# Row sums over the last axis, scaled by a constant multiplier

A Trainium2 kernel in Tile, and a series of changes to it. Each change is traced through the code, then its result is given.

The kernel flattens `x` to 16384 rows of 1024 values, and each of the 128 partitions sums 128 of them into columns of `res`, scaled by `mul`. Seven blocks of 16 rows per partition are loaded by the Sync queue into three rotating buffers; the Vector engine reduces and scales them, with the Scalar engine taking half of the seventh. The last block arrives in `pieces` split between Scalar and Vector, and its final row goes through `end` in two parts that `first` and `final` sum. Hand-written semaphores order the engines and the transfers: one per load, `dve_done` and `act_done` for compute, and one per store that Sync awaits at the end. `start_loads_at_entry` moves the leading loads that have no wait into the entry block.

## The reference

~~~python
import numpy as np
def setup_inputs():
    batch, seq, dim = 32, 512, 1024
    return {
        "x": np.random.randn(batch, seq, dim).astype(np.float32),
        "multiplier": 0.5,
    }
def reference(x: np.ndarray, multiplier: float) -> np.ndarray:
    return (np.sum(x, axis=-1) * multiplier).astype(np.float32)
import numpy as _np_drawn
_drawn = setup_inputs
def setup_inputs():
    _np_drawn.random.seed(59236596)
    return _drawn()
~~~

## The kernel

This version passes the check below.

~~~python
from contextlib import ExitStack
import concourse.bass as bass
import concourse.tile as tile
from concourse import mybir
from concourse._compat import with_exitstack
@with_exitstack
def kernel_body(
    ctx: ExitStack,
    tc: tile.TileContext,
    x: bass.AP,
    multiplier: float,
    out: bass.AP,
):
    nc = tc.nc
    tc.close()
    tc.compile()
    nc.switch_body("work")
    P = nc.NUM_PARTITIONS
    fp32 = mybir.dt.float32
    ADD = mybir.AluOpType.add
    x_flat = x.flatten_outer_dims()
    N, D = x_flat.shape
    rows = N // P
    out_flat = out.rearrange("b s -> (b s)")
    mul = float(multiplier)
    B = 16
    n_blocks = rows // B
    assert N == P * rows and rows == n_blocks * B
    own = rows - B
    x_rows = x_flat[0 : P * own, :].rearrange("(p c) d -> p c d", p=P)
    x_last = x_flat[P * own : N, :].rearrange("(p c) d -> p c d", p=P)
    out_rows = out_flat[0 : P * own].rearrange("(p c) -> p c", p=P)
    out_last = out_flat[P * own : N].rearrange("(p c) -> p c", p=P)
    def sbuf(name, *shape):
        return ctx.enter_context(nc.sbuf_tensor(name, list(shape), fp32)).ap()
    bufs = 3
    buf = [sbuf(f"xb{i}", P, B, D) for i in range(bufs)]
    sums = sbuf("sums", P, rows)
    res = sbuf("res", P, rows)
    cut = 608
    at = 640
    end = sbuf("end", P, at + D - cut)
    def sem(name):
        return nc.alloc_semaphore(name=name)
    dve_done = sem("dve_done")
    act_done = sem("act_done")
    counts = {"dve": 0, "act": 0}
    def marks(i, engine):
        s = dve_done if engine == "dve" else act_done
        i.then_inc(s, 1)
        counts[engine] += 1
        return counts[engine]
    def load(name, dst, src, free=None):
        landed = sem(name)
        i = nc.sync.dma_start(out=dst, in_=src)
        if free is not None:
            i.wait_op(dve_done, free, "sem-ge")
        i.then_inc(landed, 16)
        return landed
    def act_row(t, r, col):
        return nc.scalar.activation(
            out=t[:, r, :],
            in_=t[:, r, :],
            func=mybir.ActivationFunctionType.Copy,
            scale=mul,
            accum_out=res[:, col : col + 1],
        )
    def dve_sum(row, dst, scale):
        mid = row.shape[-1] // 2
        return nc.vector.tensor_tensor_reduce(
            out=row[:, 0:mid],
            in0=row[:, 0:mid],
            in1=row[:, mid:],
            scale=scale,
            scalar=0.0,
            op0=ADD,
            op1=ADD,
            accum_out=dst,
        )
    marks(nc.vector.memset(end[:, at - 2 : at], 0.0), "dve")
    freed = []
    for b in range(n_blocks - 1):
        c0 = b * B
        t = buf[b % bufs]
        landed = load(
            f"landed{b}",
            t,
            x_rows[:, c0 : c0 + B, :],
            freed[b - bufs] if b >= bufs else None,
        )
        h = B if b < n_blocks - 2 else B // 2
        nc.vector.wait_ge(landed, 16)
        done = marks(
            nc.vector.reduce_sum(
                out=sums[:, c0 : c0 + h], in_=t[:, 0:h, :], axis=mybir.AxisListType.X
            ),
            "dve",
        )
        freed.append(done)
        scaled = nc.vector.tensor_single_scalar(
            out=res[:, c0 : c0 + h],
            in_=sums[:, c0 : c0 + h],
            scalar=mul,
            op=mybir.AluOpType.mult,
        )
        scaled.wait_op(dve_done, done, "sem-ge")
        early_dve = marks(scaled, "dve")
        if h < B:
            nc.scalar.wait_ge(landed, 16)
            for r in range(h, B):
                i = act_row(t, r, c0 + r)
            early_act = marks(i, "act")
    c0 = (n_blocks - 1) * B
    t = buf[(n_blocks - 1) % bufs]
    nc.sync.wait_ge(dve_done, freed[n_blocks - 1 - bufs])
    pieces = [(0, 8), (8, 13), (13, 15)]
    landed = [
        load(f"landed_p{k}", t[:, lo:hi, :], x_last[:, lo:hi, :])
        for k, (lo, hi) in enumerate(pieces)
    ]
    landed_end = [
        load(f"landed_e{k}", end[:, to : to + hi - lo], x_last[:, B - 1, lo:hi])
        for k, (to, lo, hi) in enumerate(((0, 0, cut), (at, cut, D)))
    ]
    nc.sync.wait_ge(dve_done, early_dve)
    early = nc.sync.dma_start(out=out_rows, in_=res[:, 0:own])
    early.wait_op(act_done, early_act, "sem-ge")
    early_stored = sem("early_stored")
    early.then_inc(early_stored, 16)
    on_act = {4, 5, 6, 7, 11, 12, 14}
    for k, (lo, hi) in enumerate(pieces):
        on = [r for r in range(lo, hi) if r in on_act]
        nc.scalar.wait_ge(landed[k], 16)
        for r in on:
            i = act_row(t, r, c0 + r)
        late_act = marks(i, "act") if k == len(pieces) - 1 else None
        on = [r for r in range(lo, hi) if r not in on_act]
        nc.vector.wait_ge(landed[k], 16)
        for r in on:
            dve_sum(t[:, r, :], res[:, c0 + r : c0 + r + 1], mul)
    nc.vector.wait_ge(landed_end[0], 16)
    first = dve_sum(end[:, 0:cut], end[:, at - 1 : at], 1.0)
    first.then_inc(landed_end[1], 1)
    final = dve_sum(end[:, at - 2 :], res[:, rows - 1 : rows], mul)
    final.wait_op(landed_end[1], 17, "sem-ge")
    done = marks(final, "dve")
    nc.sync.wait_ge(act_done, late_act)
    store = nc.sync.dma_start(out=out_last, in_=res[:, own:])
    store.wait_op(dve_done, done, "sem-ge")
    stored = sem("stored")
    store.then_inc(stored, 16)
    nc.sync.wait_ge(early_stored, 16)
    nc.sync.wait_ge(stored, 16)
    def start_loads_at_entry(nc_):
        entry, *rest = nc_.main_func.blocks
        is_sp = lambda i: i.engine == mybir.EngineType.SP
        is_load = lambda i: type(i).__name__ == "InstDMACopy"
        for block in rest:
            body = list(block.instructions)
            own = [i for i in body if is_sp(i)]
            if not any(is_load(i) for i in own):
                continue
            lead = []
            for i in own:
                if not is_load(i) or i.sync_info.on_wait:
                    break
                lead.append(i)
            names = {i.name for i in lead}
            block.instructions = [i for i in body if i.name not in names]
            head = list(entry.instructions)
            at = next(
                k for k, i in enumerate(head) if is_sp(i) and type(i).__name__ == "InstDrain"
            )
            entry.instructions = head[:at] + lead + head[at:]
            return
    nc.at_finalize(start_loads_at_entry)
_INS = ['x', 'multiplier']
_OUTS = [((32, 512), 'float32')]
_NUMBERS = {'multiplier': 0.5}
def kernel(**inputs):
    import numpy as _np
    import concourse.bacc as _bacc
    import concourse.tile as _tile
    from concourse import mybir as _mybir
    from concourse.bass_utils import run_bass_kernel_spmd as _run
    nc = _bacc.Bacc("TRN2", target_bir_lowering=False, num_devices=1)
    arrays, args = {}, []
    for name in _INS:
        if name in _NUMBERS:
            args.append(_NUMBERS[name])
            continue
        a = _np.ascontiguousarray(inputs[name])
        if a.dtype.kind in "iu":
            a = a.astype(_np.int64)
        arrays[f"in_{name}_dram"] = a
        args.append(nc.dram_tensor(f"in_{name}_dram", a.shape, _mybir.dt.from_np(a.dtype), kind="ExternalInput").ap())
    for i, (shape, dtype) in enumerate(_OUTS):
        dt = _mybir.dt.from_np(_np.dtype(dtype))
        args.append(nc.dram_tensor(f"out_{i}_dram", shape, dt, kind="ExternalOutput").ap())
    with _tile.TileContext(nc) as tc:
        kernel_body(tc, *args)
    r = _run(nc, [arrays], core_ids=[0])
    got = tuple(r.results[0][f"out_{i}_dram"] for i in range(len(_OUTS)))
    return got[0]
~~~

## The check

Each version is built for the chip and then run in the instruction-level simulator with its race detector on. The run must end, and the outputs must be finite and agree with the reference within bounds. A version can fail by a data race (a PSUM bank conflict among them), a semaphore race, a deadlock, NaN or inf, wrong values, a read of memory that it has not written, or a refusal by the build. The simulator fills memory that was never written with NaN and refuses most reads of bytes that still belong to an earlier tile. Tile gives a tile its slot at its first write; tiles of one tag take their slots in the order in which the code first writes them, while other ready work may be reordered; a deadlock over slots is found when the kernel is built.

## Change 1, to the kernel above

~~~diff
--- before.py
+++ after.py
@@ -27,10 +27,15 @@
     n_blocks = rows // B
     assert N == P * rows and rows == n_blocks * B
     own = rows - B
+    L = 4
+    tail = B - L
+    lead0 = P * (own + tail)
     x_rows = x_flat[0 : P * own, :].rearrange("(p c) d -> p c d", p=P)
-    x_last = x_flat[P * own : N, :].rearrange("(p c) d -> p c d", p=P)
+    x_last = x_flat[P * own : lead0, :].rearrange("(p c) d -> p c d", p=P)
+    x_lead = x_flat[lead0:N, :].rearrange("(p c) d -> p c d", p=P)
     out_rows = out_flat[0 : P * own].rearrange("(p c) -> p c", p=P)
-    out_last = out_flat[P * own : N].rearrange("(p c) -> p c", p=P)
+    out_last = out_flat[P * own : lead0].rearrange("(p c) -> p c", p=P)
+    out_lead = out_flat[lead0:N].rearrange("(p c) -> p c", p=P)
     def sbuf(name, *shape):
         return ctx.enter_context(nc.sbuf_tensor(name, list(shape), fp32)).ap()
     bufs = 3
@@ -40,6 +45,8 @@
     cut = 608
     at = 640
     end = sbuf("end", P, at + D - cut)
+    lead = buf[2]
+    lead_res = sbuf("lead_res", P, L)
     def sem(name):
         return nc.alloc_semaphore(name=name)
     dve_done = sem("dve_done")
@@ -50,20 +57,20 @@
         i.then_inc(s, 1)
         counts[engine] += 1
         return counts[engine]
-    def load(name, dst, src, free=None):
+    def load(name, dst, src, free=None, on=None):
         landed = sem(name)
         i = nc.sync.dma_start(out=dst, in_=src)
         if free is not None:
-            i.wait_op(dve_done, free, "sem-ge")
+            i.wait_op(dve_done if on is None else on, free, "sem-ge")
         i.then_inc(landed, 16)
         return landed
-    def act_row(t, r, col):
+    def act_row(t, r, dst):
         return nc.scalar.activation(
             out=t[:, r, :],
             in_=t[:, r, :],
             func=mybir.ActivationFunctionType.Copy,
             scale=mul,
-            accum_out=res[:, col : col + 1],
+            accum_out=dst,
         )
     def dve_sum(row, dst, scale):
         mid = row.shape[-1] // 2
@@ -79,6 +86,7 @@
         )
     marks(nc.vector.memset(end[:, at - 2 : at], 0.0), "dve")
     freed = []
+    lead_landed = load("lead_landed", lead[:, 0:L, :], x_lead)
     for b in range(n_blocks - 1):
         c0 = b * B
         t = buf[b % bufs]
@@ -86,9 +94,15 @@
             f"landed{b}",
             t,
             x_rows[:, c0 : c0 + B, :],
-            freed[b - bufs] if b >= bufs else None,
+            freed[b - bufs] if b >= bufs else lead_act if b == 2 else None,
+            act_done if b == 2 else None,
         )
         h = B if b < n_blocks - 2 else B // 2
+        if b == 0:
+            nc.scalar.wait_ge(lead_landed, 16)
+            for r in range(L):
+                i = act_row(lead, r, lead_res[:, r : r + 1])
+            lead_act = marks(i, "act")
         nc.vector.wait_ge(landed, 16)
         done = marks(
             nc.vector.reduce_sum(
@@ -108,18 +122,18 @@
         if h < B:
             nc.scalar.wait_ge(landed, 16)
             for r in range(h, B):
-                i = act_row(t, r, c0 + r)
+                i = act_row(t, r, res[:, c0 + r : c0 + r + 1])
             early_act = marks(i, "act")
     c0 = (n_blocks - 1) * B
     t = buf[(n_blocks - 1) % bufs]
     nc.sync.wait_ge(dve_done, freed[n_blocks - 1 - bufs])
-    pieces = [(0, 8), (8, 13), (13, 15)]
+    pieces = [(0, 5), (5, 9), (9, 11)]
     landed = [
         load(f"landed_p{k}", t[:, lo:hi, :], x_last[:, lo:hi, :])
         for k, (lo, hi) in enumerate(pieces)
     ]
     landed_end = [
-        load(f"landed_e{k}", end[:, to : to + hi - lo], x_last[:, B - 1, lo:hi])
+        load(f"landed_e{k}", end[:, to : to + hi - lo], x_last[:, tail - 1, lo:hi])
         for k, (to, lo, hi) in enumerate(((0, 0, cut), (at, cut, D)))
     ]
     nc.sync.wait_ge(dve_done, early_dve)
@@ -127,12 +141,16 @@
     early.wait_op(act_done, early_act, "sem-ge")
     early_stored = sem("early_stored")
     early.then_inc(early_stored, 16)
-    on_act = {4, 5, 6, 7, 11, 12, 14}
+    lead_store = nc.sync.dma_start(out=out_lead, in_=lead_res)
+    lead_store.wait_op(act_done, lead_act, "sem-ge")
+    lead_stored = sem("lead_stored")
+    lead_store.then_inc(lead_stored, 16)
+    on_act = {3, 4, 7, 8, 10}
     for k, (lo, hi) in enumerate(pieces):
         on = [r for r in range(lo, hi) if r in on_act]
         nc.scalar.wait_ge(landed[k], 16)
         for r in on:
-            i = act_row(t, r, c0 + r)
+            i = act_row(t, r, res[:, c0 + r : c0 + r + 1])
         late_act = marks(i, "act") if k == len(pieces) - 1 else None
         on = [r for r in range(lo, hi) if r not in on_act]
         nc.vector.wait_ge(landed[k], 16)
@@ -141,15 +159,16 @@
     nc.vector.wait_ge(landed_end[0], 16)
     first = dve_sum(end[:, 0:cut], end[:, at - 1 : at], 1.0)
     first.then_inc(landed_end[1], 1)
-    final = dve_sum(end[:, at - 2 :], res[:, rows - 1 : rows], mul)
+    final = dve_sum(end[:, at - 2 :], res[:, own + tail - 1 : own + tail], mul)
     final.wait_op(landed_end[1], 17, "sem-ge")
     done = marks(final, "dve")
     nc.sync.wait_ge(act_done, late_act)
-    store = nc.sync.dma_start(out=out_last, in_=res[:, own:])
+    store = nc.sync.dma_start(out=out_last, in_=res[:, own : own + tail])
     store.wait_op(dve_done, done, "sem-ge")
     stored = sem("stored")
     store.then_inc(stored, 16)
     nc.sync.wait_ge(early_stored, 16)
+    nc.sync.wait_ge(lead_stored, 16)
     nc.sync.wait_ge(stored, 16)
     def start_loads_at_entry(nc_):
         entry, *rest = nc_.main_func.blocks
~~~

The change moves the last four row groups to the front, loading them into `buf[2]`, summing them on the Scalar engine into `lead_res`, and storing that separately. Two things are to be checked: whether block 2's load into `buf[2]` starts only after every access to `lead` there has finished, and whether `pieces`, `landed_end` and `x_lead` together cover each row past `own` once.

`lead` is `buf[2]`. It is accessed by the `lead_landed` load and by four `act_row` calls that rewrite rows 0 to 3 in place after `nc.scalar.wait_ge(lead_landed, 16)`. `lead_act = marks(i, "act")` puts the first `act_done` increment on the fourth call. The Trainium skill's PSUM page states that the ScalarE queue is strict FIFO and that an engine instruction's increment fires on completion, so `act_done` at 1 means the load and all four rows are finished. At `b == 2` the load into `buf[2]` waits for exactly that value. `lead_landed` is issued with no wait, so no circle forms.

With `own` 112 and `tail` 12, `x_last` holds 12 rows per partition and `x_lead` the remaining 4. `pieces` load rows 0 to 10 and `landed_end` loads row 11. The sums of rows 0 to 10 go to columns 112 to 122, and `final` writes column 123, which together are the slice `store` reads. `late_act`, now 3, sits on row 10, the last Scalar row. `lead_store` reads `lead_res` after `act_done` reaches 1. Every row is loaded, summed and stored once.

Verdict: it passes the check.

Result: the version passed the check.

## Change 2, to the kernel above

~~~diff
--- before.py
+++ after.py
@@ -27,10 +27,11 @@
     n_blocks = rows // B
     assert N == P * rows and rows == n_blocks * B
     own = rows - B
-    x_rows = x_flat[0 : P * own, :].rearrange("(p c) d -> p c d", p=P)
-    x_last = x_flat[P * own : N, :].rearrange("(p c) d -> p c d", p=P)
-    out_rows = out_flat[0 : P * own].rearrange("(p c) -> p c", p=P)
-    out_last = out_flat[P * own : N].rearrange("(p c) -> p c", p=P)
+    pitch = own + 1
+    x_rows = x_flat[0 : P * pitch, :].rearrange("(p c) d -> p c d", p=P)
+    x_tail = x_flat[P * pitch : N, :].rearrange("(p c) d -> p c d", p=P)
+    out_rows = out_flat[0 : P * pitch].rearrange("(p c) -> p c", p=P)
+    out_tail = out_flat[P * pitch : N].rearrange("(p c) -> p c", p=P)
     def sbuf(name, *shape):
         return ctx.enter_context(nc.sbuf_tensor(name, list(shape), fp32)).ap()
     bufs = 3
@@ -110,21 +111,20 @@
             for r in range(h, B):
                 i = act_row(t, r, c0 + r)
             early_act = marks(i, "act")
-    c0 = (n_blocks - 1) * B
     t = buf[(n_blocks - 1) % bufs]
     nc.sync.wait_ge(dve_done, freed[n_blocks - 1 - bufs])
     pieces = [(0, 8), (8, 13), (13, 15)]
     landed = [
-        load(f"landed_p{k}", t[:, lo:hi, :], x_last[:, lo:hi, :])
+        load(f"landed_p{k}", t[:, lo:hi, :], x_tail[:, lo:hi, :])
         for k, (lo, hi) in enumerate(pieces)
     ]
     landed_end = [
-        load(f"landed_e{k}", end[:, to : to + hi - lo], x_last[:, B - 1, lo:hi])
+        load(f"landed_e{k}", end[:, to : to + hi - lo], x_rows[:, own, lo:hi])
         for k, (to, lo, hi) in enumerate(((0, 0, cut), (at, cut, D)))
     ]
-    nc.sync.wait_ge(dve_done, early_dve)
-    early = nc.sync.dma_start(out=out_rows, in_=res[:, 0:own])
-    early.wait_op(act_done, early_act, "sem-ge")
+    early_end = own - B // 2
+    early = nc.sync.dma_start(out=out_rows[:, 0:early_end], in_=res[:, 0:early_end])
+    early.wait_op(dve_done, early_dve, "sem-ge")
     early_stored = sem("early_stored")
     early.then_inc(early_stored, 16)
     on_act = {4, 5, 6, 7, 11, 12, 14}
@@ -132,24 +132,32 @@
         on = [r for r in range(lo, hi) if r in on_act]
         nc.scalar.wait_ge(landed[k], 16)
         for r in on:
-            i = act_row(t, r, c0 + r)
+            i = act_row(t, r, pitch + r)
         late_act = marks(i, "act") if k == len(pieces) - 1 else None
         on = [r for r in range(lo, hi) if r not in on_act]
         nc.vector.wait_ge(landed[k], 16)
         for r in on:
-            dve_sum(t[:, r, :], res[:, c0 + r : c0 + r + 1], mul)
+            late_dve = marks(
+                dve_sum(t[:, r, :], res[:, pitch + r : pitch + r + 1], mul), "dve"
+            )
+    nc.scalar.wait_ge(dve_done, late_dve)
+    tail_store = nc.scalar.dma_start(out=out_tail, in_=res[:, pitch:rows])
+    tail_store.wait_op(act_done, late_act, "sem-ge")
+    tail_stored = sem("tail_stored")
+    tail_store.then_inc(tail_stored, 16)
     nc.vector.wait_ge(landed_end[0], 16)
     first = dve_sum(end[:, 0:cut], end[:, at - 1 : at], 1.0)
     first.then_inc(landed_end[1], 1)
-    final = dve_sum(end[:, at - 2 :], res[:, rows - 1 : rows], mul)
+    final = dve_sum(end[:, at - 2 :], res[:, own:pitch], mul)
     final.wait_op(landed_end[1], 17, "sem-ge")
     done = marks(final, "dve")
-    nc.sync.wait_ge(act_done, late_act)
-    store = nc.sync.dma_start(out=out_last, in_=res[:, own:])
+    nc.sync.wait_ge(act_done, early_act)
+    store = nc.sync.dma_start(out=out_rows[:, early_end:pitch], in_=res[:, early_end:pitch])
     store.wait_op(dve_done, done, "sem-ge")
     stored = sem("stored")
     store.then_inc(stored, 16)
     nc.sync.wait_ge(early_stored, 16)
+    nc.sync.wait_ge(tail_stored, 16)
     nc.sync.wait_ge(stored, 16)
     def start_loads_at_entry(nc_):
         entry, *rest = nc_.main_func.blocks
~~~

The change gives each partition one more row in `x_rows`, sends the remaining 15 rows through `x_tail`, and stores them from the Scalar queue. Two things are to be checked: whether the waits before `tail_store` cover every writer of `res[:, pitch:rows]`, and whether `early` and `store` each wait for all writers of their slices on either side of `early_end`.

`res[:, pitch:rows]` is columns 113 to 127. Scalar writes rows 4 to 7, 11, 12 and 14 of `t`; Vector writes rows 0 to 3, 8 to 10 and 13. `dve_done` stands at 15 after the block loop, and the eight marked `dve_sum` calls raise it to 23, so `nc.scalar.wait_ge(dve_done, late_dve)` needs all eight. `late_act` is 2, on row 14, the last `act_row` in a strict FIFO queue, and `tail_store` itself waits for it. Vector never waits on Scalar, so these waits cannot close a circle.

`early_end` is 104. Columns 0 to 103 are written by the scaling instructions of seven blocks, the last covering 96 to 103 and carrying `early_dve`, 15, which `early` awaits. `store` reads columns 104 to 112: Scalar's rows 104 to 111 end with `early_act`, 1, which Sync awaits, and column 112 is `final`, whose mark, 24, `store` awaits. Sync closes by waiting for 16 on `early_stored`, `tail_stored` and `stored`, so all three transfers have landed.

Verdict: it passes the check.

Result: the version passed the check.

## Change 3, on top of change 1

~~~diff
--- before.py
+++ after.py
@@ -45,7 +45,7 @@
     cut = 608
     at = 640
     end = sbuf("end", P, at + D - cut)
-    lead = buf[2]
+    lead = sbuf("lead", P, L, D)
     lead_res = sbuf("lead_res", P, L)
     def sem(name):
         return nc.alloc_semaphore(name=name)
@@ -57,11 +57,11 @@
         i.then_inc(s, 1)
         counts[engine] += 1
         return counts[engine]
-    def load(name, dst, src, free=None, on=None):
+    def load(name, dst, src, free=None):
         landed = sem(name)
         i = nc.sync.dma_start(out=dst, in_=src)
         if free is not None:
-            i.wait_op(dve_done if on is None else on, free, "sem-ge")
+            i.wait_op(dve_done, free, "sem-ge")
         i.then_inc(landed, 16)
         return landed
     def act_row(t, r, dst):
@@ -86,7 +86,7 @@
         )
     marks(nc.vector.memset(end[:, at - 2 : at], 0.0), "dve")
     freed = []
-    lead_landed = load("lead_landed", lead[:, 0:L, :], x_lead)
+    lead_landed = load("lead_landed", lead, x_lead)
     for b in range(n_blocks - 1):
         c0 = b * B
         t = buf[b % bufs]
@@ -94,8 +94,7 @@
             f"landed{b}",
             t,
             x_rows[:, c0 : c0 + B, :],
-            freed[b - bufs] if b >= bufs else lead_act if b == 2 else None,
-            act_done if b == 2 else None,
+            freed[b - bufs] if b >= bufs else None,
         )
         h = B if b < n_blocks - 2 else B // 2
         if b == 0:
~~~

The change gives `lead` its own SBUF tensor in place of `buf[2]` and drops the wait on `act_done` from block 2's load. Two things are to be checked: whether `lead` fits in SBUF beside `buf`, `sums`, `res`, `end` and `lead_res`, and whether block 2's load, now without a wait, touches no bytes still in use.

Per partition, each of the three buffers in `buf` takes 16 × 1024 × 4 = 65,536 bytes, 196,608 together. `sums` and `res` take 512 each, and `end` takes 1,056 × 4 = 4,224. That is 201,856 bytes before the new line. `lead = sbuf("lead", P, L, D)` asks for 4 × 1024 × 4 = 16,384 more, a total of 218,240. The Trainium skill's SBUF page gives 224 KiB active per partition, of which 16 KiB is reserved for DMA descriptors, so about 208 KiB are usable. About 11,000 bytes remain where 16,384 are needed, and the allocation of `lead` cannot succeed. It comes before `lead_res`, so it is the first request to fail.

In the version it starts from, block 2's load waited because `lead` shared `buf[2]`. Here the load is the first access to `buf[2]`, `lead` being separate, so dropping the wait would leave no hazard. That ordering never comes into play: the build stops while `kernel_body` is still reserving memory, before its first load or compute instruction is issued.

Verdict: the build refuses it.

Result: the version was refused by the build.

~~~text
AssertionError: ran out of SBUF while allocating tensor lead (dt.float32[128, 4, 1024]); need 16384B, have 10976B (base=218368, top=229344)
  line 219, in kernel: kernel_body(tc, *args)
  line 48, in kernel_body: lead = sbuf("lead", P, L, D)
  line 40, in sbuf: return ctx.enter_context(nc.sbuf_tensor(name, list(shape), fp32)).ap()
~~~

## Change 4, to the kernel above

~~~diff
--- before.py
+++ after.py
@@ -27,10 +27,14 @@
     n_blocks = rows // B
     assert N == P * rows and rows == n_blocks * B
     own = rows - B
+    tail = B - 1
+    lead0 = P * (own + tail)
     x_rows = x_flat[0 : P * own, :].rearrange("(p c) d -> p c d", p=P)
-    x_last = x_flat[P * own : N, :].rearrange("(p c) d -> p c d", p=P)
+    x_last = x_flat[P * own : lead0, :].rearrange("(p c) d -> p c d", p=P)
+    x_lead = x_flat[lead0:N, :].rearrange("(p c) d -> p c d", p=P)
     out_rows = out_flat[0 : P * own].rearrange("(p c) -> p c", p=P)
-    out_last = out_flat[P * own : N].rearrange("(p c) -> p c", p=P)
+    out_last = out_flat[P * own : lead0].rearrange("(p c) -> p c", p=P)
+    out_lead = out_flat[lead0:N].rearrange("(p c) -> p c", p=P)
     def sbuf(name, *shape):
         return ctx.enter_context(nc.sbuf_tensor(name, list(shape), fp32)).ap()
     bufs = 3
@@ -40,6 +44,8 @@
     cut = 608
     at = 640
     end = sbuf("end", P, at + D - cut)
+    lead = sbuf("lead", P, 1, D)
+    lead_res = sbuf("lead_res", P, 1)
     def sem(name):
         return nc.alloc_semaphore(name=name)
     dve_done = sem("dve_done")
@@ -79,6 +85,7 @@
         )
     marks(nc.vector.memset(end[:, at - 2 : at], 0.0), "dve")
     freed = []
+    lead_landed = load("lead_landed", lead, x_lead)
     for b in range(n_blocks - 1):
         c0 = b * B
         t = buf[b % bufs]
@@ -113,13 +120,13 @@
     c0 = (n_blocks - 1) * B
     t = buf[(n_blocks - 1) % bufs]
     nc.sync.wait_ge(dve_done, freed[n_blocks - 1 - bufs])
-    pieces = [(0, 8), (8, 13), (13, 15)]
+    pieces = [(0, 7), (7, 12), (12, 14)]
     landed = [
         load(f"landed_p{k}", t[:, lo:hi, :], x_last[:, lo:hi, :])
         for k, (lo, hi) in enumerate(pieces)
     ]
     landed_end = [
-        load(f"landed_e{k}", end[:, to : to + hi - lo], x_last[:, B - 1, lo:hi])
+        load(f"landed_e{k}", end[:, to : to + hi - lo], x_last[:, tail - 1, lo:hi])
         for k, (to, lo, hi) in enumerate(((0, 0, cut), (at, cut, D)))
     ]
     nc.sync.wait_ge(dve_done, early_dve)
@@ -127,7 +134,10 @@
     early.wait_op(act_done, early_act, "sem-ge")
     early_stored = sem("early_stored")
     early.then_inc(early_stored, 16)
-    on_act = {4, 5, 6, 7, 11, 12, 14}
+    lead_store = nc.sync.dma_start(out=out_lead, in_=lead_res)
+    lead_stored = sem("lead_stored")
+    lead_store.then_inc(lead_stored, 16)
+    on_act = {4, 5, 6, 10, 11, 13}
     for k, (lo, hi) in enumerate(pieces):
         on = [r for r in range(lo, hi) if r in on_act]
         nc.scalar.wait_ge(landed[k], 16)
@@ -141,15 +151,16 @@
     nc.vector.wait_ge(landed_end[0], 16)
     first = dve_sum(end[:, 0:cut], end[:, at - 1 : at], 1.0)
     first.then_inc(landed_end[1], 1)
-    final = dve_sum(end[:, at - 2 :], res[:, rows - 1 : rows], mul)
+    final = dve_sum(end[:, at - 2 :], res[:, rows - 2 : rows - 1], mul)
     final.wait_op(landed_end[1], 17, "sem-ge")
     done = marks(final, "dve")
     nc.sync.wait_ge(act_done, late_act)
-    store = nc.sync.dma_start(out=out_last, in_=res[:, own:])
+    store = nc.sync.dma_start(out=out_last, in_=res[:, own : own + tail])
     store.wait_op(dve_done, done, "sem-ge")
     stored = sem("stored")
     store.then_inc(stored, 16)
     nc.sync.wait_ge(early_stored, 16)
+    nc.sync.wait_ge(lead_stored, 16)
     nc.sync.wait_ge(stored, 16)
     def start_loads_at_entry(nc_):
         entry, *rest = nc_.main_func.blocks
~~~

The change splits off one row per partition as `x_lead`, loads it into `lead`, stores `lead_res` to `out_lead`, and shortens the last block by a row. Two things are to be checked: whether `lead_res` holds the scaled sums of `lead` when `lead_store` reads it, and whether `pieces` and `final` write every column of `res[:, own : own + tail]`.

`lead_res` appears in two lines: its allocation, `lead_res = sbuf("lead_res", P, 1)`, and `lead_store = nc.sync.dma_start(out=out_lead, in_=lead_res)`. The tensor `lead` appears only in its allocation and as the destination of the `lead_landed` load. No `dve_sum` or `act_row` call takes `lead` as input, and no `accum_out` names `lead_res`. When Sync issues `lead_store`, after `early`, it therefore reads 128 values that no instruction has ever written. Whatever those bytes hold would go to `out_lead` in place of the sums, so the output rows from `lead0` on would be wrong.

The shortened block itself is consistent. `pieces` sum rows 0 to 13 into columns 112 to 125, and `final` sums row 14 into column `rows - 2`, 126. `own + tail` is 127, so `store` reads 112 to 126, all written.

No engine waits on `lead_landed`. The unwritten read happens when `lead_store` executes.

Verdict: it reads memory that it has not written, or goes out of bounds.

Result: the version read memory that it had not written, or went out of bounds.

~~~text
RuntimeError: Attempt to read data for sbuf tensor lead_res (id: 13) accessed memory that's uninitialized
~~~

## Change 5, to the kernel above

~~~diff
--- before.py
+++ after.py
@@ -113,7 +113,7 @@
     c0 = (n_blocks - 1) * B
     t = buf[(n_blocks - 1) % bufs]
     nc.sync.wait_ge(dve_done, freed[n_blocks - 1 - bufs])
-    pieces = [(0, 8), (8, 13), (13, 15)]
+    pieces = [(0, 7), (7, 12), (12, 14)]
     landed = [
         load(f"landed_p{k}", t[:, lo:hi, :], x_last[:, lo:hi, :])
         for k, (lo, hi) in enumerate(pieces)
~~~

The change shortens the three `pieces` of the last block to (0, 7), (7, 12) and (12, 14), leaving the rest as it was. Two things are to be checked: whether every column of `res[:, own:]` is written before `store` reads it, and whether `late_act` is attached to an instruction that follows all the last block's Scalar rows.

`own` is 112 and `c0` is 112, so row r of the last block belongs in column 112 + r. `pieces` now cover rows 0 to 6, 7 to 11 and 12 to 13. The loop over them writes columns 112 to 125, whichever engine takes each row. `landed_end` still loads `x_last[:, B - 1, lo:hi]`, row 15, and `final` writes `res[:, rows - 1 : rows]`, column 127. Row 14 is neither loaded nor summed, so column 126 has no writer: the block loop stops at column 111. `store` reads `res[:, own:]`, columns 112 to 127, and so reads one column per partition that was never written.

`on_act` still lists 4, 5, 6, 7, 11, 12 and 14. The pieces give Scalar rows 4 to 6, then 7 and 11, then 12; row 14 falls outside every range. In the last piece `i` is row 12, the last Scalar instruction, so `late_act`, 2, is sound. The waits before `store` are met, and it then reads the gap at column 126.

Verdict: it reads memory that it has not written, or goes out of bounds.

Result: the version read memory that it had not written, or went out of bounds.

~~~text
RuntimeError: Attempt to read data for sbuf tensor res (id: 10) accessed memory that's partially uninitialized
~~~

## Change 6, to the kernel above

~~~diff
--- before.py
+++ after.py
@@ -27,10 +27,14 @@
     n_blocks = rows // B
     assert N == P * rows and rows == n_blocks * B
     own = rows - B
+    tail = B - 1
+    lead0 = P * (own + tail)
     x_rows = x_flat[0 : P * own, :].rearrange("(p c) d -> p c d", p=P)
-    x_last = x_flat[P * own : N, :].rearrange("(p c) d -> p c d", p=P)
+    x_last = x_flat[P * own : lead0, :].rearrange("(p c) d -> p c d", p=P)
+    x_lead = x_flat[lead0:N, :].rearrange("(p c) d -> p c d", p=P)
     out_rows = out_flat[0 : P * own].rearrange("(p c) -> p c", p=P)
-    out_last = out_flat[P * own : N].rearrange("(p c) -> p c", p=P)
+    out_last = out_flat[P * own : lead0].rearrange("(p c) -> p c", p=P)
+    out_lead = out_flat[lead0:N].rearrange("(p c) -> p c", p=P)
     def sbuf(name, *shape):
         return ctx.enter_context(nc.sbuf_tensor(name, list(shape), fp32)).ap()
     bufs = 3
@@ -40,6 +44,8 @@
     cut = 608
     at = 640
     end = sbuf("end", P, at + D - cut)
+    lead = sbuf("lead", P, 1, D)
+    lead_res = sbuf("lead_res", P, 1)
     def sem(name):
         return nc.alloc_semaphore(name=name)
     dve_done = sem("dve_done")
@@ -79,6 +85,7 @@
         )
     marks(nc.vector.memset(end[:, at - 2 : at], 0.0), "dve")
     freed = []
+    lead_landed = load("lead_landed", lead, x_lead)
     for b in range(n_blocks - 1):
         c0 = b * B
         t = buf[b % bufs]
@@ -89,6 +96,9 @@
             freed[b - bufs] if b >= bufs else None,
         )
         h = B if b < n_blocks - 2 else B // 2
+        if b == 0:
+            nc.vector.wait_ge(lead_landed, 16)
+            marks(dve_sum(lead[:, 0, :], lead_res, mul), "dve")
         nc.vector.wait_ge(landed, 16)
         done = marks(
             nc.vector.reduce_sum(
@@ -113,13 +123,13 @@
     c0 = (n_blocks - 1) * B
     t = buf[(n_blocks - 1) % bufs]
     nc.sync.wait_ge(dve_done, freed[n_blocks - 1 - bufs])
-    pieces = [(0, 8), (8, 13), (13, 15)]
+    pieces = [(0, 7), (7, 12), (12, 14)]
     landed = [
         load(f"landed_p{k}", t[:, lo:hi, :], x_last[:, lo:hi, :])
         for k, (lo, hi) in enumerate(pieces)
     ]
     landed_end = [
-        load(f"landed_e{k}", end[:, to : to + hi - lo], x_last[:, B - 1, lo:hi])
+        load(f"landed_e{k}", end[:, to : to + hi - lo], x_last[:, tail - 1, lo:hi])
         for k, (to, lo, hi) in enumerate(((0, 0, cut), (at, cut, D)))
     ]
     nc.sync.wait_ge(dve_done, early_dve)
@@ -127,7 +137,10 @@
     early.wait_op(act_done, early_act, "sem-ge")
     early_stored = sem("early_stored")
     early.then_inc(early_stored, 16)
-    on_act = {4, 5, 6, 7, 11, 12, 14}
+    lead_store = nc.sync.dma_start(out=out_lead, in_=lead_res)
+    lead_stored = sem("lead_stored")
+    lead_store.then_inc(lead_stored, 16)
+    on_act = {4, 5, 6, 10, 11, 13}
     for k, (lo, hi) in enumerate(pieces):
         on = [r for r in range(lo, hi) if r in on_act]
         nc.scalar.wait_ge(landed[k], 16)
@@ -145,11 +158,12 @@
     final.wait_op(landed_end[1], 17, "sem-ge")
     done = marks(final, "dve")
     nc.sync.wait_ge(act_done, late_act)
-    store = nc.sync.dma_start(out=out_last, in_=res[:, own:])
+    store = nc.sync.dma_start(out=out_last, in_=res[:, own : own + tail])
     store.wait_op(dve_done, done, "sem-ge")
     stored = sem("stored")
     store.then_inc(stored, 16)
     nc.sync.wait_ge(early_stored, 16)
+    nc.sync.wait_ge(lead_stored, 16)
     nc.sync.wait_ge(stored, 16)
     def start_loads_at_entry(nc_):
         entry, *rest = nc_.main_func.blocks
~~~

The change takes one row per partition out of the last block, sums it early on the Vector engine into `lead_res`, and stores it to `out_lead`. Two things are to be checked: whether the column `final` writes belongs to the slice `res[:, own : own + tail]` that `store` reads, and whether `lead_store` is ordered after the write of `lead_res`.

`tail` is 15, so `store` reads `res[:, own : own + tail]`, columns 112 to 126. `pieces` cover rows 0 to 13 and write columns 112 to 125. Row 14 arrives through `landed_end`, as `x_last[:, tail - 1, lo:hi]`, and `final` sums it. But `final` keeps the destination `res[:, rows - 1 : rows]`, and `rows` is 128, so the sum lands in column 127. Column 127 lies outside every store, while column 126 lies inside `store` and has no writer: the block loop ends at 111 and the pieces at 125. When `dve_done` and `act_done` reach their values, `store` reads 128 unwritten elements at column 126.

`lead_store` is correctly ordered. Vector waits for `lead_landed` at 16, and its `dve_sum` into `lead_res` carries the second `dve_done` increment, after the memset's. With fourteen more from the seven blocks, `early_dve` is 16. Sync passes `nc.sync.wait_ge(dve_done, early_dve)` before it issues `lead_store`, so `lead_res` is complete by then. The fault is the column `final` writes.

Verdict: it reads memory that it has not written, or goes out of bounds.

Result: the version read memory that it had not written, or went out of bounds.

~~~text
RuntimeError: Attempt to read data for sbuf tensor res (id: 10) accessed memory that's partially uninitialized
~~~

## Change 7, on top of change 2

~~~diff
--- before.py
+++ after.py
@@ -157,7 +157,6 @@
     stored = sem("stored")
     store.then_inc(stored, 16)
     nc.sync.wait_ge(early_stored, 16)
-    nc.sync.wait_ge(tail_stored, 16)
     nc.sync.wait_ge(stored, 16)
     def start_loads_at_entry(nc_):
         entry, *rest = nc_.main_func.blocks
~~~

The change removes the Sync engine's closing wait on `tail_stored`, the semaphore that `tail_store` increments. Two things are to be checked: whether `tail_store` is certain to have landed in `out_tail` by the time the run ends, and whether the remaining waits on `early_stored` and `stored` cover every transfer that must complete.

`tail_store` is issued by `nc.scalar.dma_start` and moves `res[:, pitch:rows]`, 15 columns per partition, to `out_tail`. Its only completion signal is `tail_store.then_inc(tail_stored, 16)`. In the version it starts from, one line reads that semaphore, Sync's closing wait, and the diff deletes it. Scalar issues nothing after `tail_store`, and issuing a transfer is not finishing it: the Trainium skill's DMA page says that only the full count of 16 shows that all data has landed. With no engine waiting for that count, the program can end while the 1,920 values are still on their way.

The remaining waits cover other transfers. `early_stored` reports columns 0 to 103 and `stored` reports columns 104 to 112, both on Sync's queue. `store` waits for `early_act`, 1, and for `final`'s mark on `dve_done`, 24; neither is raised by `tail_store`. Reaching `stored` at 16 therefore orders nothing after Scalar's transfer. The increments on `tail_stored` are left with no engine behind them at the end.

Verdict: it fails with a semaphore race.

Result: the version failed with a semaphore race.

~~~text
SemaphoreRace: The program ends on core 0 but no engine of the core is ordered after these semaphore increments. Wait for each on core 0 before the program ends (a plain Pool drain also waits for Pool's own DMAs):
  semaphore $115 tail_stored: Activation (I-150) (incremented it to 16)
~~~

## Change 8, to the kernel above

~~~diff
--- before.py
+++ after.py
@@ -27,10 +27,14 @@
     n_blocks = rows // B
     assert N == P * rows and rows == n_blocks * B
     own = rows - B
+    tail = B - 1
+    lead0 = P * (own + tail)
     x_rows = x_flat[0 : P * own, :].rearrange("(p c) d -> p c d", p=P)
-    x_last = x_flat[P * own : N, :].rearrange("(p c) d -> p c d", p=P)
+    x_last = x_flat[P * own : lead0, :].rearrange("(p c) d -> p c d", p=P)
+    x_lead = x_flat[lead0:N, :].rearrange("(p c) d -> p c d", p=P)
     out_rows = out_flat[0 : P * own].rearrange("(p c) -> p c", p=P)
-    out_last = out_flat[P * own : N].rearrange("(p c) -> p c", p=P)
+    out_last = out_flat[P * own : lead0].rearrange("(p c) -> p c", p=P)
+    out_lead = out_flat[lead0:N].rearrange("(p c) -> p c", p=P)
     def sbuf(name, *shape):
         return ctx.enter_context(nc.sbuf_tensor(name, list(shape), fp32)).ap()
     bufs = 3
@@ -40,6 +44,8 @@
     cut = 608
     at = 640
     end = sbuf("end", P, at + D - cut)
+    lead = sbuf("lead", P, 1, D)
+    lead_res = sbuf("lead_res", P, 1)
     def sem(name):
         return nc.alloc_semaphore(name=name)
     dve_done = sem("dve_done")
@@ -79,6 +85,7 @@
         )
     marks(nc.vector.memset(end[:, at - 2 : at], 0.0), "dve")
     freed = []
+    lead_landed = load("lead_landed", lead, x_lead)
     for b in range(n_blocks - 1):
         c0 = b * B
         t = buf[b % bufs]
@@ -89,6 +96,9 @@
             freed[b - bufs] if b >= bufs else None,
         )
         h = B if b < n_blocks - 2 else B // 2
+        if b == 0:
+            nc.vector.wait_ge(lead_landed, 16)
+            marks(dve_sum(lead[:, 0, :], lead_res, mul), "dve")
         nc.vector.wait_ge(landed, 16)
         done = marks(
             nc.vector.reduce_sum(
@@ -119,7 +129,7 @@
         for k, (lo, hi) in enumerate(pieces)
     ]
     landed_end = [
-        load(f"landed_e{k}", end[:, to : to + hi - lo], x_last[:, B - 1, lo:hi])
+        load(f"landed_e{k}", end[:, to : to + hi - lo], x_last[:, tail - 1, lo:hi])
         for k, (to, lo, hi) in enumerate(((0, 0, cut), (at, cut, D)))
     ]
     nc.sync.wait_ge(dve_done, early_dve)
@@ -127,7 +137,10 @@
     early.wait_op(act_done, early_act, "sem-ge")
     early_stored = sem("early_stored")
     early.then_inc(early_stored, 16)
-    on_act = {4, 5, 6, 7, 11, 12, 14}
+    lead_store = nc.sync.dma_start(out=out_lead, in_=lead_res)
+    lead_stored = sem("lead_stored")
+    lead_store.then_inc(lead_stored, 16)
+    on_act = {4, 5, 6, 10, 11, 13}
     for k, (lo, hi) in enumerate(pieces):
         on = [r for r in range(lo, hi) if r in on_act]
         nc.scalar.wait_ge(landed[k], 16)
@@ -141,15 +154,16 @@
     nc.vector.wait_ge(landed_end[0], 16)
     first = dve_sum(end[:, 0:cut], end[:, at - 1 : at], 1.0)
     first.then_inc(landed_end[1], 1)
-    final = dve_sum(end[:, at - 2 :], res[:, rows - 1 : rows], mul)
+    final = dve_sum(end[:, at - 2 :], res[:, rows - 2 : rows - 1], mul)
     final.wait_op(landed_end[1], 17, "sem-ge")
     done = marks(final, "dve")
     nc.sync.wait_ge(act_done, late_act)
-    store = nc.sync.dma_start(out=out_last, in_=res[:, own:])
+    store = nc.sync.dma_start(out=out_last, in_=res[:, own : own + tail])
     store.wait_op(dve_done, done, "sem-ge")
     stored = sem("stored")
     store.then_inc(stored, 16)
     nc.sync.wait_ge(early_stored, 16)
+    nc.sync.wait_ge(lead_stored, 16)
     nc.sync.wait_ge(stored, 16)
     def start_loads_at_entry(nc_):
         entry, *rest = nc_.main_func.blocks
~~~

The change sums one row per partition early through `lead` into `lead_res`, shortens `x_last` to 15 rows, and points `final` at column `rows - 2`, with `pieces` unchanged. Two things are to be checked: whether the `pieces` row 14 and `final` leave the right value in any `res` column they share, and whether `lead_store` runs after `lead_res` is written.

Row 14 of `x_last`, its last since `tail` is 15, is loaded twice: the piece (13, 15) brings it into `t`, and `landed_end` brings it into `end`. `on_act` holds 4, 5, 6, 10, 11 and 13, so row 14 goes to Vector, whose `dve_sum` writes column 112 + 14 = 126. `final` writes column `rows - 2`, also 126. Both writers are on Vector, a strict FIFO queue, with `first` between them, and `final` waits for 17 on `landed_end[1]`, which includes the increment `first` makes on completion. The later write therefore lands last, and both values are the same row's sum times `mul`. The pieces also write columns 112 to 125, so `store` finds all of 112 to 126 written.

`lead_res` is written by a Vector `dve_sum` after `lead_landed` reaches 16, carrying the second `dve_done` increment. `early_dve` counts the memset, this sum and two marks for each of seven blocks: 16. Sync waits for that count before it issues `lead_store`, so the sums are in place, and it awaits `lead_stored` at the end.

Verdict: it passes the check.

Result: the version passed the check.

## Change 9, on top of change 8

~~~diff
--- before.py
+++ after.py
@@ -123,7 +123,7 @@
     c0 = (n_blocks - 1) * B
     t = buf[(n_blocks - 1) % bufs]
     nc.sync.wait_ge(dve_done, freed[n_blocks - 1 - bufs])
-    pieces = [(0, 8), (8, 13), (13, 15)]
+    pieces = [(0, 7), (7, 12), (12, 14)]
     landed = [
         load(f"landed_p{k}", t[:, lo:hi, :], x_last[:, lo:hi, :])
         for k, (lo, hi) in enumerate(pieces)
~~~

The change shortens `pieces` to (0, 7), (7, 12) and (12, 14), so the last of the 15 rows in `x_last` arrives only through `landed_end`. Two things are to be checked: whether `pieces` and `final` still write every column of `res[:, own : own + tail]`, and whether `late_act` still marks the last Scalar row given `on_act`.

`own` is 112 and `tail` is 15, so `store` reads columns 112 to 126. The pieces (0, 7), (7, 12) and (12, 14) cover rows 0 to 13 without gap or overlap and write columns 112 to 125. Row 14 comes through `end`, because `landed_end` reads `x_last[:, tail - 1, lo:hi]`, and `final` writes `res[:, rows - 2 : rows - 1]`, column 126. Each of the 15 columns has exactly one writer. In the last block `t[:, 14, :]` no longer receives a load, and no call there reads it.

`on_act` is 4, 5, 6, 10, 11 and 13. The first piece gives Scalar rows 4 to 6, the second rows 10 and 11, the third row 13. In the last piece `i` is therefore row 13, the last Scalar instruction, and `late_act` is 2. Scalar's queue is strict FIFO, so that count covers the rows before it. Vector takes rows 0 to 3, 7 to 9 and 12, all ahead of `final` in its own FIFO queue. `store` waits for `final`'s mark, 17, and Sync for `late_act`, so every writer precedes the read.

Verdict: it passes the check.

Result: the version passed the check.

## Change 10, to the kernel above

~~~diff
--- before.py
+++ after.py
@@ -141,7 +141,7 @@
     nc.vector.wait_ge(landed_end[0], 16)
     first = dve_sum(end[:, 0:cut], end[:, at - 1 : at], 1.0)
     first.then_inc(landed_end[1], 1)
-    final = dve_sum(end[:, at - 2 :], res[:, rows - 1 : rows], mul)
+    final = dve_sum(end[:, at - 2 :], res[:, rows - 2 : rows - 1], mul)
     final.wait_op(landed_end[1], 17, "sem-ge")
     done = marks(final, "dve")
     nc.sync.wait_ge(act_done, late_act)
~~~

The change moves the destination of `final` from column `rows - 1` of `res` to column `rows - 2`. Two things are to be checked: whether every column of `res[:, own:]` has been written with its own row's sum when `store` reads it, and whether `final` and the Scalar engine's `act_row` calls write separate columns of `res`.

`store` reads `res[:, own:]`, columns 112 to 127. The pieces cover rows 0 to 14 and write columns 112 to 126. Row 15 goes through `end`, and `final` now puts its sum in column `rows - 2`, 126. Column 127 is left with no writer, and column 126 has two, for two different rows.

Row 14 is in `on_act`, so Scalar writes column 126 with `act_row(t, r, c0 + r)` once `landed[2]` reaches 16. `final` writes the same column from Vector. Vector waits for `landed[2]` too, but that places both engines after the load and not after each other. `final` itself waits for `landed_end[1]` at 17, made of 16 from the load and 1 from `first`, and Scalar contributes to neither. The increment on row 14 raises `act_done` to 2, yet only Sync waits for that, before `store`. The two writes to column 126 are unordered.

The unwritten column 127 would be read by `store`, but `store` waits for `final`'s mark on `dve_done`, so the conflicting write comes first.

Verdict: it fails with a data race.

Result: the version failed with a data race.

~~~text
RaceCondition: Single-core race (core 0)
WRITE(res) without proper synchronization with prior op WRITE(res) which is Activation instruction #15, but this WRITE is only synchronized with Activation instructions through #0.
Prior Instruction I-147 : ACT Activation wait:S[landed_p2]>=16 out=[dt.float32@xb1_set+14336:[[16384, 128], [1, 1024]], dt.float32@res_set+126:[[128, 128], [1, 1]]] in=[dt.float32@xb1_set+14336:[[16384, 128], [1, 1024]], 0, 0.5, 0] func=ActivationFunctionType.Copy  update:S[act_done]++1
[cut]
~~~
